# A change to a kernel

A Trainium2 kernel in raw Bass. Each change is traced through the code before it is run; then its result is given, and at the end why.

## The inputs

From the reference program:

~~~python
D_MODEL = 1024
BATCH = 1
SEQ = 1024
DEPTH = 2
DEC_BATCH = 8
DEC_SEQ = 8
PAST_LEN = 1024
PAGE_SIZE = 128
HEAD_DIM = 64
N_HEADS_A = 8
N_HEADS_B = 4
DIL_PAIRS = ((128, 1), (512, 4), (2048, 16))
WIN_MAX = 2048
Q_BLOCK = 128
ROPE_THETA = 500000.0
ROPE_DIM = HEAD_DIM // 4
A_W = N_HEADS_A * HEAD_DIM
B_W = N_HEADS_B * 2 * HEAD_DIM
D_IN = 3 * A_W + 3 * B_W
D_MIX = A_W + B_W
SPLITS = [A_W, 2 * A_W, 3 * A_W, 3 * A_W + B_W, 3 * A_W + 2 * B_W]
POOL_WINDOWS = (2, 4, 8, 16)
POOL_MAX = 16
POOL_STATE = POOL_MAX - 1
POOL_GROUP = D_MODEL // len(POOL_WINDOWS)
D_FF = -(-8 * D_MODEL // (3 * 256)) * 256
N_AB_LAYERS = (DEPTH + 1) // 2
N_POOL_LAYERS = DEPTH // 2
RMS_EPS = 1e-6
SUBLN_EPS = 1e-5
NEG = -1e30
kernel_name = 'hybrid_dilated_diff_pool_decoder_step'
_drawn_inputs = setup_inputs
def setup_inputs(seed: int = 0) -> dict:
    key = jax.random.key(seed)
    ks = jax.random.split(key, 24)
    f32 = jnp.float32
    n_pages = PAST_LEN // PAGE_SIZE
    n_phys = (5 * DEC_BATCH * n_pages + 3) // 4
    win = min(WIN_MAX, PAST_LEN)
    def nrm(k, shape, scale=1.0):
        return jax.random.normal(k, shape, f32) * scale
    perm = jax.random.permutation(ks[7], n_phys)[: DEC_BATCH * n_pages]
    page_table = perm.reshape(DEC_BATCH, n_pages).astype(jnp.int32)
    return {
        'x_prompt': nrm(ks[0], (BATCH, SEQ, D_MODEL)),
        'x_sample': nrm(ks[1], (DEC_BATCH, DEC_SEQ, D_MODEL)),
        'cache_k_b': nrm(ks[2], (N_AB_LAYERS, n_phys, PAGE_SIZE, N_HEADS_B, 2 * HEAD_DIM)),
        'cache_v_b': nrm(ks[3], (N_AB_LAYERS, n_phys, PAGE_SIZE, N_HEADS_B, 2 * HEAD_DIM)),
        'cache_win_k_a': nrm(ks[4], (N_AB_LAYERS, DEC_BATCH, win, N_HEADS_A, HEAD_DIM)),
        'cache_win_v_a': nrm(ks[5], (N_AB_LAYERS, DEC_BATCH, win, N_HEADS_A, HEAD_DIM)),
        'state_pool': nrm(ks[6], (N_POOL_LAYERS, DEC_BATCH, POOL_STATE, D_MODEL)),
        'page_table': page_table,
        'ln_mix': 1.0 + nrm(ks[8], (DEPTH, D_MODEL), 0.05),
        'ln_ffn': 1.0 + nrm(ks[9], (DEPTH, D_MODEL), 0.05),
        'ln_final': 1.0 + nrm(ks[10], (D_MODEL,), 0.05),
        'w_in': nrm(ks[11], (N_AB_LAYERS, D_MODEL, D_IN), D_MODEL ** -0.5),
        'w_out': nrm(ks[12], (N_AB_LAYERS, D_MIX, D_MODEL), D_MIX ** -0.5),
        'lambda_q1': nrm(ks[13], (N_AB_LAYERS, HEAD_DIM), 0.1),
        'lambda_k1': nrm(ks[14], (N_AB_LAYERS, HEAD_DIM), 0.1),
        'lambda_q2': nrm(ks[15], (N_AB_LAYERS, HEAD_DIM), 0.1),
        'lambda_k2': nrm(ks[16], (N_AB_LAYERS, HEAD_DIM), 0.1),
        'subln_g': 1.0 + nrm(ks[17], (N_AB_LAYERS, 2 * HEAD_DIM), 0.05),
        'pool_w': nrm(ks[18], (N_POOL_LAYERS, len(POOL_WINDOWS), POOL_GROUP, POOL_GROUP), POOL_GROUP ** -0.5),
        'pool_scale': 0.5 + nrm(ks[19], (N_POOL_LAYERS, D_MODEL), 0.05),
        'w_gate': nrm(ks[20], (DEPTH, D_MODEL, D_FF), D_MODEL ** -0.5),
        'w_up': nrm(ks[21], (DEPTH, D_MODEL, D_FF), D_MODEL ** -0.5),
        'w_down': nrm(ks[22], (DEPTH, D_FF, D_MODEL), D_FF ** -0.5),
    }
def setup_inputs(seed=0):
    import zlib
    import numpy as np
    out = dict(_drawn_inputs(seed))
    spreads = {}
    factors = {}
    for name, (base, spread) in spreads.items():
        noise = np.random.default_rng([zlib.crc32(name.encode()), seed]).standard_normal(out[name].shape)
        drawn = base * np.exp(spread * noise) if base else spread * noise
        out[name] = jnp.asarray(drawn.astype(out[name].dtype))
    for name, factor in factors.items():
        out[name] = (out[name] * factor).astype(out[name].dtype)
    return out
~~~

## The kernel

This version passes the check below. Parts that the changes do not touch are left out, as marked.

~~~python
from contextlib import ExitStack
import numpy as np
import concourse.bass as bass
from concourse import mybir
F32 = mybir.dt.float32
F32R = mybir.dt.float32r
I32 = mybir.dt.int32
ALU = mybir.AluOpType
ACT = mybir.ActivationFunctionType
AX = mybir.AxisListType
P = 128
D = 1024
KD = D // P
S = 1024
DB, T = 8, 8
NS = DB * T
NT = S + NS
NTILE = S // P
FF = 2816
PAIRS = FF // 256
CH = ((0, 364), (364, 364), (728, 360))
NC = len(CH)
CW = 364
PAST = 1024
PAGE = 128
# ... lines 26 to 31 stand in the diff
OFF = {}
W = 0
for _name, _n in (("ident", 128), ("cs", 9 * 32), ("maskA", 1024), ("maskB", 1024), ("decA", 1024), ("newA", 120),
                  ("newB", 120), ("comb0", 32), ("comb1", 32), ("corr", 64)):
    OFF[_name] = (W, _n)
    W += _n
CONST_W = W
def shape_constants():
    c = np.zeros((P, CONST_W), np.float32)
    def put(name, a):
        o, n = OFF[name]
        c[:a.shape[0], o:o + n] = a.reshape(a.shape[0], n)
    def times(off):
        return (((off >= 0) & (off <= 128)).astype(int) + ((off >= 0) & (off <= 512) & (off % 4 == 0))
                + ((off >= 0) & (off <= 2048) & (off % 16 == 0)))
    def log8(n):
        return np.where(n > 0, 8.0 * np.log(np.maximum(n, 1)), NEG).astype(np.float32)
    put("ident", np.eye(P, dtype=np.float32))
    inv = np.float32(500000.0) ** (-np.arange(8, dtype=np.float32) * np.float32(2.0) / np.float32(16))
    pos = np.zeros((9, P), np.float32)
    pos[:8] = np.arange(S).reshape(8, P)
# ... lines 53 to 71 left out
def build_step(nc, d):
    st = ExitStack()
    with st:
# ... lines 75 to 87 left out
        rest = at[0]
        def placed(name, off, shape, dt=F32):
            return nc.alloc_sbuf_tensor_at(name, shape, dt, offset=off)
        ws = [placed("ws0", rest, [P, 2, 2048], F32R), placed("ws1", rest + 32768, [P, 2, 2048], F32R),
              placed("ws2", rest + 49152, [P, 2, 2048], F32R)]
        wraw = placed("wraw", rest + 16384, [P, 2, 2048])
        hh = placed("hh", rest + 65536, [P, 2, 2, 2, NT], F32R)
        act_s = placed("act_s", rest + 100352, [P, 2, CW])
        act_h = placed("act_h", rest + 100352 + 2912, [P, 2, CW])
        nrm = rest + 106176 - 18880
# ... lines 98 to 100 left out
        xin = placed("xin", rest, [P, 3, D])
        grow = placed("grow", rest + 12288, [49, P])
        lamrow = placed("lamrow", rest + 12800, [1, 4, 64])
        lamtmp = placed("lamtmp", rest + 14080, [1, 2, 64])
        wp = placed("wp", rest, [P, 2, 2, KD, 512], F32R)
        wpraw = placed("wpraw", rest + 65536, [P, 2, 4, 512])
        tok = placed("tok", rest + 81920, [P, 3, 512])
        toks = placed("toks", rest + 88064, [NS, 6, 512])
        cs = placed("cs", rest + 100352, [P, 9, 32])
        rope = placed("rope", rest + 101504, [P, 2, 2, 128])
        osam = placed("osam", rest + 103552, [P, 2, 4, NS])
        kraw = placed("kraw", xn_at, [P, 2, 8, 512])
        vraw = placed("vraw", xn_at + 32768, [P, 2, 8, 512])
        q = rest
        dkT = placed("dkT", q, [P, 4, PAST])
        dse = placed("dse", q + 16384, [P, 2, PAST + NS])
        dpT = placed("dpT", q + 25088, [P, 2, 9, P])
        dom = placed("dom", q + 34304, [P, P])
        qblk = placed("qblk", q + 34816, [P, 2, DB, 4, 32])
        qcur = placed("qcur", q + 43008, [P, 2, 4, 32])
        knT = placed("knT", q + 44032, [P, 2, 4, NS])
        dmask = placed("dmask", q + 46080, [P, 2, PAST + NS])
        dnew = placed("dnew", q + 54784, [P, 2, 120])
        comb = placed("comb", q + 55744, [P, 3, 32])
        dmix = placed("dmix", q + 56128, [P, 2, 64])
        dstat = placed("dstat", q + 56640, [P, 2, 4])
        ptab = placed("ptab", q + 56704, [1, DB * NPAGE], I32)
# ... lines 128 to 138 stand in the diff
        pa = placed("pa", rest + 32768 + KD * PADW * 4, [P, 2, PADW])
        pf = placed("pf", rest + 32768 + (KD + 2) * PADW * 4, [P, NT])
        stin = placed("stin", rest + 32768 + KD * PADW * 4, [DB * STATE, D])
        corr = placed("corr", nrm - 256, [P, 4, 16])
        yf = placed("yf", xn_at, [P, KD, NT])
        yrow = placed("yrow", rest, [P, 3, D])
        prow = placed("prow", rest + 32768 + KD * PADW * 4, [P, 2, D])
        ps = st.enter_context(nc.psum_tensor("ps", [P, 8, 512], F32))
        pcomp = placed("pcomp", nrm, [P, KD, STATE * (DB + 1)])
        qs_dram = nc.dram_tensor("q_rows", [2, S, 512], F32, kind="Internal").ap()
        def sem(name):
            return st.enter_context(nc.semaphore(name))
        consts = d["consts"]
        def const(name, rows=P):
            o, n = OFF[name]
            return consts[0:rows, o:o + n]
        s_const = sem("s_const")
        s_xin = [sem(f"s_xin{i}") for i in range(3)]
        s_ones = sem("s_ones")
        s_xt = sem("s_xt")
# ... lines 159 to 167 left out
        s_tok = sem("s_tok")
# ... lines 169 to 171 left out
        s_sstore = sem("s_sstore")
# ... lines 173 to 188 left out
        s_pm = sem("s_pm")
        s_qkv = [sem(f"s_qkv{i}") for i in range(2)]
        s_qt, s_qte = sem("s_qt"), sem("s_qte")
        s_s, s_sm, s_nm, s_e, s_rd, s_p = (sem(n) for n in ("s_s", "s_sm", "s_nm", "s_e", "s_rd", "s_p"))
        s_tu, s_rdx, s_cmb, s_small = sem("s_tu"), sem("s_rdx"), sem("s_cmb"), sem("s_small")
# ... lines 194 to 235 left out
        def b_chunk(w):
            hd, c = divmod(w, 3)
            if c == 2:
                return osam[:, 1, hd], NS, S
            return ob[:, hd, c * 512:(c + 1) * 512], 512, c * 512
# ... lines 241 to 244 left out
            return it * 2 + (mix * 4 + half)
        def groups_before(pair):
            mix, it, half = pair
            return (it * 2 + half) * (12 if mix else 24) + (96 if mix else 0)
        def groups_through(mix, w):
            return sum((x // 2 + 4) // 4 for x in range(w + 1) if x % 2 or not mix)
        def prompt_loop(eng, start, body):
            start((0, 0, 0))
            with eng.Fori(0, 2) as it:
                body((0, it, 0), (0, it, 1), 16)
                body((0, it, 1), (0, it + 1, 0), it * 16 + 16)
            for it in range(2):
                body((1, it, 0), (1, it, 1), 32)
                body((1, it, 1), (1, 1, 0) if it == 0 else None, 32)
        def prompt_dve(dve):
            tt, ts, stt = dve.tensor_tensor, dve.tensor_scalar, dve.scalar_tensor_tensor
            def masked(pair, v, turned):
                u = number(pair) * 16 + v
                n = P * (v // 2 + 1)
                dve.wait_ge(s_s, u + 1)
# ... lines 265 to 279 stand in the diff
                    dve.wait_ge(s_rdx, (it * 2 + half) * 8 + (w // 2 + 1))
                    ts(st_[:, 3:4], st_[:, 0:1], small[:, 6:7], None, ALU.mult).then_inc(s_rd, 1)
# ... lines 282 to 289 stand in the diff
                mix, it, half = pair
                if mix and w % 2 == 0:
                    return
                jj, t0 = number(pair), groups_before(pair)
                i, s = w // 2, 0 if mix else w % 2
                if w == mix:
                    dve.wait_ge(s_pv, jj * 2)
                if w == 8 + mix:
                    dve.wait_ge(s_pv, jj * 2 + 1)
                t = groups_through(mix, w - 1)
                for k0 in range(0, i + 1, 4):
                    cnt = min(4, i + 1 - k0)
                    dve.wait_ge(s_tp, t0 + (t + 1))
                    dve.tensor_copy(pT[:, s, k0:k0 + cnt, (i % 4) * P:(i % 4) * P + P],
                                    ps[:, 4 + t % 2, 0:cnt * P].rearrange("p (k n) -> p k n", n=P)).then_inc(s_tpe, 1)
                    t += 1
            def low(pair, g):
                mix, it, half = pair
                if mix == 0:
                    dve.wait_ge(s_ohi, number(pair) * 2 + (g + 1))
                    o = xn[:, bass.ds(it * 2 + half, 1), :, g * 512:(g + 1) * 512].rearrange("p a q n -> p (a q) n")
# ... lines 311 to 336 stand in the diff
            def qk_out(pair, r):
                act.wait_ge(s_qt, number(pair) * 4 + (r + 1))
                dst = (qT, kT)[r // 2][:, (r % 2) * 512:(r % 2) * 512 + 512]
                act.activation(dst, ps[:, 6 + r % 2], ACT.Copy).then_inc(s_qte, 1)
# ... lines 341 to 348 stand in the diff
                dst = (ob[:, bass.ds(it * 2 + half, 1), g * 512:(g + 1) * 512] if mix else
                       xn[:, bass.ds(it * 2 + half, 1), 0, g * 512:(g + 1) * 512])
                act.activation(dst.rearrange("p a n -> p (a n)"), ps[:, 6 + g], ACT.Copy).then_inc(s_ohi, 1)
# ... lines 352 to 370 stand in the diff
            mm = pe.matmul
            def turn_qk(pair, rs, before=None):
                mix, it, half = pair
                jj = number(pair)
                for r in rs:
                    if r == 0:
                        pe.wait_ge(s_qkv[half], it * 48 + (48 + 96 * mix))
                        if before is not None:
                            pe.wait_ge(s_ohi, jj * 2 - 1)
                            pe.wait_ge(s_olo, 8 if before else jj * 2 - 1)
                    if r >= 2:
                        pe.wait_ge(s_qte, jj * 4 + (r - 1))
                    for i in range(4):
                        q_ = pe.transpose(ps[:, 6 + r % 2, i * P:(i + 1) * P], qkv[:, half, r // 2, 4 * (r % 2) + i], ident[:])
                    q_.then_inc(s_qt, 1)
            def scores(pair, v, first=False):
                jj = number(pair)
                i, s = v // 2, v % 2
                n = P * (i + 1)
                if v == 0:
                    pe.wait_ge(s_qte, jj * 4 + 4)
                if not first:
                    pe.wait_ge(s_sm, jj * 16 + (v - 1))
                h64 = slice(64 * s, 64 * s + 64)
                for a in range(0, n, 512):
                    w = min(512, n - a)
                    q_ = mm(ps[:, 2 * s + a // 512, 0:w], qT[h64, i * P:(i + 1) * P], kT[h64, a:a + w], start=True, stop=True)
                q_.then_inc(s_s, 1)
            def turn_p(pair, w):
                mix, it, half = pair
                if mix and w % 2 == 0:
                    return
                i, t0, t = w // 2, groups_before(pair), groups_through(mix, w - 1)
                if mix:
# ... lines 405 to 411 stand in the diff
                        pe.wait_ge(s_tpe, t0 + (t - 1))
                    else:
                        pe.wait_ge(s_tpe, t0)
                    for k in range(k0, k0 + cnt):
                        q_ = pe.transpose(ps[:, 4 + t % 2, (k - k0) * P:(k - k0 + 1) * P], src[:, k * P:(k + 1) * P], ident[:])
                    q_.then_inc(s_tp, 1)
                    t += 1
            def values(pair, g, more=False):
                mix, it, half = pair
                jj = number(pair)
                pe.wait_ge(s_ohi, jj * 2)
                pe.wait_ge(s_olo, 8 if mix else jj * 2)
                pe.wait_ge(s_qte, jj * 4 + (8 if more else 4))
                pe.wait_ge(s_tpe, groups_before(pair) + groups_through(mix, 7 + 8 * g))
                nk = 4 * (g + 1)
                for kt in range(nk):
                    q0 = max(0, kt - 4 * g) * P
                    for s in range(1 if mix else 2):
                        rows = slice(0, P) if mix else slice(64 * s, 64 * s + 64)
                        q_ = mm(ps[rows, 6 + g, q0:512], qkv[:, half, 2, kt, rows], pT[:, s, kt, q0:512],
                                start=(kt == 0), stop=(kt == nk - 1))
# ... lines 433 to 457 stand in the diff
            return ps[:, 4 + j % 2].rearrange("p (k n) -> p k n", n=P)
        def sample_cols(row):
            return row[:, 16 + S:PADW].rearrange("p (b t) -> p b t", t=24)
        def by_sample(row):
            return row.rearrange("p (b t) -> p b t", t=T)
        KINDS = ("gate", "up", "down")
        TWOS = (PAIRS - 1) // 2
        @block.sync
        def _(sp):
            sp.dma_start(ident[:], const("ident")).then_inc(s_const, 16)
            for i in range(9):
                n = P if i < 8 else NS
                if i >= 3:
                    sp.wait_ge(s_xt, i - 2)
                src = d["x_prompt"][0, i * P:(i + 1) * P] if i < 8 else d["x_sample"].rearrange("b t n -> (b t) n")
                sp.dma_start(xin[0:n, i % 3], src).then_inc(s_xin[i % 3], 16)
                if i == 1:
                    for name, r0, rows in (("ln_mix", 0, 16), ("ln_ffn", 16, 16), ("ln_final", 32, 8), ("pool_scale", 40, 8),
                                           ("subln_g", 48, 1)):
                        src = d[name] if name == "ln_final" else d[name].rearrange("l n -> (l n)")
                        sp.dma_start(grow[r0:r0 + rows], src.rearrange("(k p) -> k p", p=P)).then_inc(s_const, 16)
                    for j, name in enumerate(("lambda_q1", "lambda_k1", "lambda_q2", "lambda_k2")):
                        sp.dma_start(lamrow[:, j], d[name]).then_inc(s_const, 16)
            w_in = d["w_in"][0].rearrange("(k p) n -> p k n", p=P)
            for m in range(12):
                g, half = divmod(m, 2)
                if m >= 2:
                    sp.wait_ge(s_plo, m - 1)
                sp.dma_start(wpraw[:, m % 2], w_in[:, 4 * half:4 * half + 4, g * 512:(g + 1) * 512]).then_inc(s_praw[m % 2], 16)
                if m == 1:
                    sp.wait_ge(s_xlo, 24)
                    sp.wait_ge(s_xhi, 24)
                    sp.dma_start(cs[:], const("cs").rearrange("p (i c) -> p i c", i=9)).then_inc(s_cs, 16)
            sp.wait_ge(s_tok, 54)
            sp.wait_ge(s_rope, 36)
            for name, dst in (("decA", dmask[:, 0, 0:PAST]), ("newA", dnew[:, 0]), ("newB", dnew[:, 1]), ("comb0", comb[:, 0]),
                              ("comb1", comb[:, 1])):
                sp.dma_start(dst, const(name)).then_inc(s_dc, 16)
            sp.dma_start(ptab[:], d["page_table"].rearrange("b n -> (b n)").rearrange("(a n) -> a n", a=1)).then_inc(s_pt, 16)
            sp.wait_ge(s_pt, 16)
            def load_window(b, raw, name, s):
                sp.dma_start(raw[:, 0], d[name][0, b].rearrange("(p j) h n -> p j (h n)", j=8)).then_inc(s[0], 16)
            def load_pages(pages, raw, name, s):
                for j, page in enumerate(pages):
                    sp.dma_start(raw[:, 1, j], d[name][0, bass.ds(page, 1)].rearrange("a p h n -> p (a h n)")).then_inc(s[1], 16)
            def page_numbers(b):
                return [sp.value_load(ptab[0:1, bass.ds(b * NPAGE + j, 1)], min_val=0, max_val=NPHYS - 1) for j in range(NPAGE)]
            load_window(0, kraw, "cache_win_k_a", s_dk)
            load_window(0, vraw, "cache_win_v_a", s_dv)
            pages = page_numbers(0)
            load_pages(pages, kraw, "cache_k_b", s_dk)
            load_pages(pages, vraw, "cache_v_b", s_dv)
            turned, used = (sp.alloc_register(n) for n in ("turned", "used"))
            for r in (turned, used):
                sp.reg_mov(r, 0)
            with sp.Fori(0, DB - 1) as b:
                pages = page_numbers(b + 1)
                for paged, names in enumerate((("cache_win_k_a", "cache_win_v_a"), ("cache_k_b", "cache_v_b"))):
                    sp.reg_add(turned, turned, 8)
                    sp.reg_add(used, used, 1)
                    n_turned, n_used = (sp.snap(r) for r in (turned, used))
                    for raw, name, s, done, n in ((kraw, names[0], s_dk, s_dtr, n_turned), (vraw, names[1], s_dv, s_dpv, n_used)):
                        sp.wait_ge(done, n)
                        if paged:
                            load_pages(pages, raw, name, s)
                        else:
                            load_window(b + 1, raw, name, s)
            sp.wait_ge(s_dos, 2 * DB)
            for i, n in enumerate((16, 16, 16)):
                sp.wait_ge(s_store[i], 16 * n)
            for mix in range(2):
                if mix:
                    sp.wait_ge(s_sm, 64)
                sp.dma_start(pmask[:], const("maskB" if mix else "maskA")).then_inc(s_pm, 16)
                kn, vn = ("o_kb_p", "o_vb_p") if mix else ("o_wk_p", "o_wv_p")
                srcs = (qs_dram[mix].rearrange("(i p) n -> p i n", p=P),
                        d[kn][0, 0].rearrange("(i p) h n -> p i (h n)", p=P),
                        d[vn][0, 0].rearrange("(i p) h n -> p i (h n)", p=P))
                for j in range(4):
                    if 4 * mix + j >= 2:
                        sp.wait_ge(s_pv, 2 * (4 * mix + j - 1))
                    for a in range(3):
                        sp.dma_start(qkv[:, j % 2, a], srcs[a][:, :, j * P:(j + 1) * P]).then_inc(s_qkv[j % 2], 16)
            sp.wait_ge(s_ol, 13)
            def load(kind, layer, b, n, slot):
                if not (isinstance(n, int) and n < 2):
                    sp.wait_ge(s_wlo, n - 1)
                k = {"down": 2, "pool": 8}.get(kind, 8)
                sp.dma_start(wraw[:, slot].rearrange("p (k n) -> p k n", k=k), unit_src(kind, layer, b)).then_inc(s_raw[slot], 16)
            for u in range(4):
                load("out", 0, u, u, u % 2)
            for layer in range(2):
# ... lines 550 to 553 left out
                with sp.Fori(0, (PAIRS - 1) // 2) as i:
# ... lines 555 to 559 left out
                if layer == 0:
                    load("pool", 0, 0, 37, 1)
                    sp.wait_ge(s_acc, FFN_A[0] + PAIRS * ADD_PER)
                    sp.dma_start(corr[:], const("corr").rearrange("p (g n) -> p g n", g=4)).then_inc(s_corr, 16)
                    sp.dma_start(stin[:], d["state_pool"][0].rearrange("b t n -> (b t) n")).then_inc(s_st, 16)
        @block.gpsimd
        def _(pool):
            for g in range(6):
# ... lines 568 to 582 left out
                if g in (4, 5):
                    dst = d["o_kb_s" if g == 4 else "o_vb_s"][0].rearrange("b t h n -> (b t) (h n)")
                    pool.dma_start(dst, toks[:, g]).then_inc(s_sstore, 16)
                if g in (1, 2):
                    dst = d["o_wk_s" if g == 1 else "o_wv_s"][0].rearrange("b t h n -> b t (h n)")
                    for b in range(DB):
                        pool.dma_start(dst[b, PAST - T:PAST], toks[b * T:(b + 1) * T, g]).then_inc(s_sstore, 16)
            pool.wait_ge(s_sstore, 16 * (2 + 2 * DB))
            def move_window(b):
                for src, dst in (("cache_win_k_a", "o_wk_s"), ("cache_win_v_a", "o_wv_s")):
                    a, o = (d[n][0, bass.ds(b, 1)].rearrange("a t h n -> (a t) (h n)") for n in (src, dst))
                    pool.dma_start(o[0:PAST - T], a[T:PAST]).then_inc(s_win, 16)
            for mix in range(2):
                with pool.Fori(0, 2) as it:
                    for half in range(2):
                        pool.wait_ge(s_pm, 16 * (mix + 1))
                        move_window(it * 2 + (mix * 4 + half))
                        for v in range(16):
                            if mix and v % 2:
                                continue
                            u = it * 32 + (mix * 64 + half * 16 + v)
                            n = P * (v // 2 + 1)
                            pool.wait_ge(s_rd, u + 1)
                            buf = sm[:, v % 4, 0:n]
                            pool.tensor_tensor(buf, buf, pstat[:, v % 4, 3:4].to_broadcast([P, n]), ALU.mult).then_inc(s_p, 1)
            pool.wait_ge(s_win, 32 * DB)
            pool.wait_ge(s_prow, 2)
            pool.dma_start(d["o_pl_p"][0, 0], prow[0:STATE, 0]).then_inc(s_pout, 16)
            pool.dma_start(d["o_pl_s"][0].rearrange("b t n -> (b t) n"), prow[0:DB * STATE, 1]).then_inc(s_pout, 16)
            pool.wait_ge(s_pout, 32)
            for i in range(9):
                n = P if i < 8 else NS
                pool.wait_ge(s_oe, i + 1)
                dst = d["o_y_p"][0, i * P:(i + 1) * P] if i < 8 else d["o_y_s"].rearrange("b t n -> (b t) n")
                pool.dma_start(dst, yrow[0:n, i % 3]).then_inc(s_out[i % 3], 16)
            for i in range(3):
                pool.wait_ge(s_out[i], 48)
        @block.scalar
        def _(act):
            for i in range(9):
                n = P if i < 8 else NS
                act.wait_ge(s_xt, i + 1)
                act.activation(x[:, :, i * P:i * P + n], T2(i % 2, n), ACT.Copy).then_inc(s_x, 1)
            act.wait_ge(s_lam, 2)
            act.activation(small[0:1, 2:4], small[0:1, 0:2], ACT.Exp).then_inc(s_lamv, 1)
            def norm(r):
                for k in range(KD):
# ... lines 630 to 639 left out
                for c, (c0, cn) in enumerate(CH):
                    act.activation(rstd[:, c0:c0 + cn], ps[:, c, 0:cn], ACT.Sqrt, bias=small[:, 8:9], scale=1.0 / D).then_inc(s_rt, 1)
# ... lines 642 to 682 left out
            def dec_act(b, m, last=False):
                dd = b * 2 + m
                first = isinstance(dd, int) and dd == 0
                act.wait_ge(s_dnm, dd + 1)
                act.activation(dse[:, m], dse[:, m], ACT.Exp, bias=dstat[:, m, 1:2], scale=0.125,
                               accum_out=dstat[:, m, 2:3]).then_inc(s_de, 1)
                if not first:
# ... lines 690 to 693 left out
                if not first:
# ... lines 695 to 698 left out
            with act.Fori(1, DB - 1) as b:
                dec_act(b, 0)
                dec_act(b, 1)
            dec_act(DB - 1, 0)
            dec_act(DB - 1, 1, True)
            out_rows(2 * DB - 1)
            to_osam(DB - 1, 1)
            prompt_act(act)
            act.activation(xn[:, 0:4, 0, S:NT], osam[:, 0], ACT.Copy).then_inc(s_oh, 1)
            for w in range(13):
                if w < 12:
                    if w >= 2:
                        act.wait_ge(s_oss, w - 1)
                    src, n, _ = b_chunk(w)
                    act.wait_ge(s_ohi, 16)
                    act.activation(osq[:, w % 2, 0:n], src, ACT.Square).then_inc(s_osq, 1)
                if w >= 1:
                    src, n, _ = b_chunk(w - 1)
                    act.wait_ge(s_oss, w)
                    act.activation(orms[:, w - 1, 0:n], ps[:, (w - 1) % 2, 0:n], ACT.Sqrt, bias=small[:, 9:10],
                                   scale=1.0 / P).then_inc(s_ort, 1)
            for w in range(12):
                src, n, t0 = b_chunk(w)
                act.wait_ge(s_osc, w + 1)
                act.activation(xn[:, 4 + w // 3, 0, t0:t0 + n], src, ACT.Copy).then_inc(s_oh, 1)
# ... lines 724 to 726 left out
            def ffn_hi(layer, b, kinds, par=0):
                for kind in kinds:
                    if kind == "down":
                        act.wait_ge(s_acc, b * ADD_PER + FFN_A[layer])
                    elif isinstance(b, int) and b == 0:
# ... lines 732 to 735 left out
            def hidden(layer, b, par):
                g0 = b * GU_PER + FFN_G[layer]
                first = isinstance(b, int) and b == 0
                act.wait_ge(s_acc, FFN_A[layer] if first else b * ADD_PER + (FFN_A[layer] - ADD_PER))
                for n in range(GU_PER + 1):
                    if n < GU_PER:
                        act.wait_ge(s_gu, g0 + (n + 1))
                        if not (first and layer == 0 and n < 2):
# ... lines 744 to 751 left out
                    if n == 2 and not first:
# ... lines 753 to 784 left out
            act.activation(prow[0:DB * STATE, 1], R2(1, DB * STATE), ACT.Copy).then_inc(s_prow, 1)
# ... lines 786 to 794 left out
        def _(dve):
            tt, ts, stt = dve.tensor_tensor, dve.tensor_scalar, dve.scalar_tensor_tensor
# ... lines 797 to 800 left out
            for j in range(2):
                dve.tensor_tensor_reduce(lamtmp[:, j], lamrow[:, 2 * j], lamrow[:, 2 * j + 1], 1.0, 0.0, ALU.mult, ALU.add,
# ... lines 803 to 808 left out
            ts(small[0:1, 4:5], small[0:1, 10:11], LAM0, None, ALU.add).then_inc(s_small, 1)
            dve.wait_ge(s_lamb, 1)
            dve.tensor_copy(small[:, 5:6], ps[:, 7, 0:1]).then_inc(s_small, 1)
            ts(small[:, 6:7], ps[:, 7, 0:1], -1.0, None, ALU.mult).then_inc(s_small, 1)
            dve.wait_ge(s_gains, 1)
            ts(small[:, 7:8], gains[:, 48:49], 1.0 - LAM0, None, ALU.mult).then_inc(s_small, 1)
            dve.wait_ge(s_small, 5)
            def norm(r):
# ... lines 817 to 822 left out
                if r == 2:
                    pieces = ((0, 364), (364, 364), (728, 296), (S, NS))
# ... lines 825 to 832 left out
                for c, (c0, cn) in enumerate(pieces):
                    dve.wait_ge(s_rstd, NC * r + min(c, 2) + 1)
                    for k in range(KD):
                        f = c * KD + k
                        src, rs = x[:, k, c0:c0 + cn], rstd[:, c0:c0 + cn]
# ... lines 838 to 841 left out
                        elif r == 4:
                            dst = yf[:, k, c0:c0 + cn]
                        elif c < 3:
                            dst = yp[:, k, 16 + c0:16 + c0 + cn]
                        else:
                            dst, src, rs = sample_cols(yp[:, k])[:, :, 16:24], by_sample(src), by_sample(rs)
                        stt(dst, src, gains[:, GAIN[r] + k:GAIN[r] + k + 1], rs, ALU.mult, ALU.mult).then_inc(s_xf, 1)
# ... lines 849 to 863 left out
            for g in range(6):
                for i in range(9 if g in ROPE0 else 0):
# ... lines 866 to 872 left out
                    tt(co, r16, cs[0:n, i:i + 1, 0:16].to_broadcast([n, 8, 16]), ALU.mult).then_inc(s_ropeP, 1)
                    tt(si, r16, cs[0:n, i:i + 1, 16:32].to_broadcast([n, 8, 16]), ALU.mult).then_inc(s_ropeP, 1)
                    dve.wait_ge(s_ropeP, 2 * c + 2)
                    tt(r16[:, :, 0:8], co[:, :, 0:8], si[:, :, 8:16], ALU.subtract)
                    tt(r16[:, :, 8:16], co[:, :, 8:16], si[:, :, 0:8], ALU.add).then_inc(s_rope, 1)
# ... lines 878 to 883 left out
            stt(comb[:, 2], comb[:, 1], small[:, 6:7], comb[:, 0], ALU.mult, ALU.add).then_inc(s_cmbd, 1)
# ... lines 885 to 901 left out
            def dec_dve(b, m, final):
# ... lines 903 to 906 left out
                dve.tensor_tensor_reduce(dse[:, m], ps[:, 0:3].rearrange("p a n -> p (a n)")[:, 0:PAST + NS], dmask[:, m], 1.0,
                                         -3.0e38, ALU.add, ALU.max, dstat[:, m, 0:1]).then_inc(s_dsm, 1)
                dve.wait_ge(s_dsm, dd + 1)
                ts(dstat[:, m, 1:2], dstat[:, m, 0:1], -0.125, None, ALU.mult).then_inc(s_dnm, 1)
# ... lines 911 to 918 left out
                ts(*mix_w, dstat[:, m, 3:4], None, ALU.mult).then_inc(s_dmx, 1)
# ... lines 920 to 925 left out
            with dve.Fori(0, DB - 1) as b:
                dec_dve(b, 0, False)
                dec_dve(b, 1, False)
            dec_dve(DB - 1, 0, True)
            dec_dve(DB - 1, 1, True)
            prompt_dve(dve)
            dve.wait_ge(s_oh, 1)
            tt(xn[:, 0:4, 1, S:NT], osam[:, 0], xn[:, 0:4, 0, S:NT].bitcast(F32), ALU.subtract).then_inc(s_ol, 1)
            for w in range(13):
                if w < 12:
                    src, n, _ = b_chunk(w)
# ... lines 937 to 939 left out
                    stt(src, src, small[:, 7:8], orms[:, w, 0:n], ALU.mult, ALU.mult).then_inc(s_osc, 1)
                if w >= 1:
                    src, n, t0 = b_chunk(w - 1)
                    dve.wait_ge(s_oh, w + 1)
                    o = xn[:, 4 + (w - 1) // 3, :, t0:t0 + n]
                    tt(o[:, 1], src, o[:, 0].bitcast(F32), ALU.subtract).then_inc(s_ol, 1)
# ... lines 946 to 950 left out
            def add(a, idx, scale=None):
# ... lines 952 to 955 left out
                if scale is None:
                    tt(dst, ps[:, 4 + idx % 4, 0:cn], dst, ALU.add).then_inc(s_added, 1)
                else:
                    stt(dst, ps[:, 4 + idx % 4, 0:cn], scale, dst, ALU.mult, ALU.add).then_inc(s_added, 1)
            def hidden(layer, b, par):
                g0 = b * GU_PER + FFN_G[layer]
                first = isinstance(b, int) and b == 0
                for n in range(GU_PER + 1):
                    if n < GU_PER:
                        dve.wait_ge(s_silu, g0 + (n + 1))
                        if not (first and layer == 0 and n < 2):
                            dve.wait_ge(s_hlo, g0 + (n - 1))
                        cn = CH[n % NC][1]
                        tt(act_h[:, n % 2, 0:cn], act_s[:, n % 2, 0:cn], ps[:, 2 * (n % 2) + 1, 0:cn], ALU.mult).then_inc(s_h, 1)
# ... lines 970 to 975 left out
                    if n == 3 and not first:
                        ffn_lo(layer, b - 1, "down", 1 - par)
            def adds(layer, b, splits=()):
                for idx in range(ADD_PER):
                    add(b * ADD_PER + (FFN_A[layer] + idx), idx)
# ... lines 981 to 1003 left out
            for idx in range(ADD_PER):
                add(idx, idx)
# ... lines 1006 to 1010 left out
            dve.memset(yp[:, :, 16 + S:PADW].rearrange("p k (b t) -> p k b t", t=24)[:, :, :, 0:1], 0.0).then_inc(s_pz, 1)
            dve.wait_ge(s_stt, 1)
            for a in range(2):
                src = ps[:, 4 + a].rearrange("p (k n) -> p k n", n=P)[:, :, 0:DB * STATE]
                for k in range(4):
                    dve.tensor_copy(sample_cols(yp[:, 4 * a + k])[:, :, 1:16], src[:, k].rearrange("p (b t) -> p b t", t=STATE)).then_inc(s_yp, 1)
# ... lines 1017 to 1020 left out
            dve.tensor_copy(pcomp[:, :, 0:STATE], yp[:, :, 1 + S:16 + S])
# ... lines 1022 to 1025 left out
            for k in range(KD):
                g = k // 2
                src = yp[:, k]
# ... lines 1029 to 1031 left out
                for e in range(g + 1):
# ... lines 1033 to 1036 left out
                    tt(dst[:, lead:PADW], src[:, lead:PADW], src[:, lead - step:PADW - step], ALU.add).then_inc(s_lvl, 1)
                    level += 1
                    src = dst
                    lead += 2 * step
                dve.wait_ge(s_lvl, level)
                tt(src[:, 16:32], src[:, 16:32], corr[:, g], ALU.mult).then_inc(s_lvl, 1)
# ... lines 1043 to 1045 left out
                stt(pf[:, 0:S], src[:, 16:16 + S], w, yp[:, k, 16:16 + S], ALU.mult, ALU.subtract)
                stt(by_sample(pf[:, S:NT]), sample_cols(src)[:, :, 16:24], w, sample_cols(yp[:, k])[:, :, 16:24],
                    ALU.mult, ALU.subtract).then_inc(s_pf, 1)
# ... lines 1049 to 1051 left out
            for idx in range(ADD_PER):
                kk = idx // NC
                add(PAIRS * ADD_PER + FFN_A[0] + idx, idx, gains[:, 40 + kk:41 + kk])
# ... lines 1055 to 1057 left out
        def _(pe):
# ... lines 1059 to 1087 left out
            for g in range(6):
                pe.wait_ge(s_plo, 2 * g + 2)
                for i in range(9):
# ... lines 1091 to 1097 left out
                    elif m < 3:
                        pe.wait_ge(s_rt, 3)
                    elif m >= 6:
# ... lines 1101 to 1110 left out
            def dec_transposes(b, m):
                dd = b * 2 + m
                first = isinstance(b, int) and b == 0 and m == 0
                pe.wait_ge(s_dk[m], (b + 1) * (128 if m else 16))
                for j in range(8):
                    if not (first and j < 2):
# ... lines 1117 to 1162 left out
            def dec_step(b, m, last=False):
                dd = b * 2 + m
                nxt = (b + 1, 0) if m else (b, 1)
                if not last:
                    dec_transposes(*nxt)
# ... lines 1168 to 1170 left out
                if not last:
                    dec_scores(*nxt)
# ... lines 1173 to 1177 left out
            with pe.Fori(1, DB - 1) as b:
                dec_step(b, 0)
                dec_step(b, 1)
            dec_step(DB - 1, 0)
            dec_step(DB - 1, 1, True)
            dec_combine(2 * DB - 1, 1)
# ... lines 1184 to 1204 left out
            def hidden(layer, b):
                g0 = b * GU_PER + FFN_G[layer]
                first = isinstance(b, int) and b == 0
                pe.wait_ge(s_wlo, unit_of(layer, "up", b) + 1)
                for n in range(GU_PER):
                    j, c = divmod(n, NC)
                    if first and j == 0:
                        f0 = 24 * (1 + layer) + 8 * (c + 1)
                        pe.wait_ge(s_xlo, f0)
                    if not (first and layer == 0 and n < 2):
                        pe.wait_ge(s_h, g0 + (n - 1))
                    elif n == 0:
# ... lines 1217 to 1242 left out
            for k in range(KD):
                q_ = pe.transpose(ps[:, 4 + k // 4, (k % 4) * P:(k % 4) * P + DB * STATE], stin[:, k * P:(k + 1) * P], ident[0:120, 0:120])
# ... lines 1245 to 1248 left out
            for k in range(KD):
                pe.transpose(R2(0, STATE)[:, k * P:(k + 1) * P], pcomp[:, k, 0:STATE], ident[:])
                q_ = pe.transpose(R2(1, DB * STATE)[:, k * P:(k + 1) * P], pcomp[:, k, STATE:], ident[:])
# ... lines 1252 to 1276 left out
_OUTS = [("o_y_p", (1, S, D)), ("o_y_s", (DB, T, D)),
         ("o_kb_p", (1, 1, S, 4, 128)), ("o_vb_p", (1, 1, S, 4, 128)),
         ("o_kb_s", (1, DB, T, 4, 128)), ("o_vb_s", (1, DB, T, 4, 128)),
         ("o_wk_p", (1, 1, S, 8, 64)), ("o_wv_p", (1, 1, S, 8, 64)),
         ("o_wk_s", (1, DB, PAST, 8, 64)), ("o_wv_s", (1, DB, PAST, 8, 64)),
         ("o_pl_p", (1, 1, STATE, D)), ("o_pl_s", (1, DB, STATE, D))]
# ... lines 1283 to 1300 left out
~~~

## The check

Each version is built for the chip and then run in the instruction-level simulator with its race detector on. The run must end, and the outputs must be finite and agree with the reference within bounds. A version can fail by a data race, a semaphore race, a deadlock, NaN or inf, wrong values, a read of memory that it has not written, or a refusal by the build. The simulator fills memory that was never written with NaN and refuses most reads of bytes that still belong to an earlier tile.

## Change 1, to the kernel above

~~~diff
--- before.py
+++ after.py
@@ -26,6 +26,7 @@
 NPAGE = PAST // PAGE
 NPHYS = 80
 NEG = -1e30
+RING, LAG = 8, 3
 LAM0 = 0.2
 PADW = 16 + S + DB * 24
 STATE = 15
@@ -128,11 +129,11 @@
         qkv = placed("qkv", rest, [P, 2, 3, 8, 128])
         qT = placed("qT", rest + 24576, [P, S])
         kT = placed("kT", rest + 28672, [P, S])
-        sm = placed("sm", rest + 32768, [P, 4, S])
-        pT = placed("pT", rest + 49152, [P, 2, 8, 512])
-        ob = placed("ob", rest + 65536, [P, 4, S])
-        pmask = placed("pmask", rest + 81920, [P, S])
-        pstat = placed("pstat", rest + 86016, [P, 4, 4])
+        sm = placed("sm", rest + 32768, [P, RING, S])
+        pT = placed("pT", rest + 65536, [P, 2, 8, 512])
+        ob = placed("ob", rest + 81920, [P, 4, S])
+        pmask = placed("pmask", rest + 98304, [P, S])
+        pstat = placed("pstat", rest + 102400, [P, RING, 4])
         osq = placed("osq", rest + 24576, [P, 2, 512])
         orms = placed("orms", rest + 32768, [P, 12, 512])
         yp = placed("yp", rest + 32768, [P, KD, PADW])
@@ -265,15 +266,15 @@
                 if turned is not None:
                     dve.wait_ge(s_tp, turned)
                 dve.memset(small[:, 11:12], 0.0)
-                st_ = pstat[:, v % 4]
-                dve.tensor_tensor_reduce(sm[:, v % 4, 0:n], ps[:, 2 * (v % 2):2 * (v % 2) + 2].rearrange("p a n -> p (a n)")[:, 0:n],
+                st_ = pstat[:, v % RING]
+                dve.tensor_tensor_reduce(sm[:, v % RING, 0:n], ps[:, 2 * (v % 2):2 * (v % 2) + 2].rearrange("p a n -> p (a n)")[:, 0:n],
                                          pmask[:, S - n:S], 1.0, -3.0e38, ALU.add, ALU.max, st_[:, 0:1]).then_inc(s_sm, 1)
                 dve.wait_ge(s_sm, u + 1)
                 ts(st_[:, 1:2], st_[:, 0:1], -0.125, None, ALU.mult).then_inc(s_nm, 1)
             def weight(pair, w):
                 mix, it, half = pair
                 u = number(pair) * 16 + w
-                st_ = pstat[:, w % 4]
+                st_ = pstat[:, w % RING]
                 dve.wait_ge(s_e, u + 1)
                 if mix and w % 2:
                     dve.reciprocal(st_[:, 0:1], st_[:, 2:3]).then_inc(s_rdx, 1)
@@ -282,8 +283,8 @@
                     dve.wait_ge(s_rd, u + 1)
                     dve.wait_ge(s_p, (it * 2 + half) * 8 + (64 + w // 2 + 1))
                     n = P * (w // 2 + 1)
-                    first = sm[:, (w - 1) % 4, 0:n]
-                    stt(first, sm[:, w % 4, 0:n], st_[:, 3:4], first, ALU.mult, ALU.add).then_inc(s_cmb, 1)
+                    first = sm[:, (w - 1) % RING, 0:n]
+                    stt(first, sm[:, w % RING, 0:n], st_[:, 3:4], first, ALU.mult, ALU.add).then_inc(s_cmb, 1)
                 else:
                     dve.reciprocal(st_[:, 3:4], st_[:, 2:3]).then_inc(s_rd, 1)
             def gather(pair, w):
@@ -311,26 +312,28 @@
                     tt(o[:, 1], ps[:, 6 + g], o[:, 0].bitcast(F32), ALU.subtract).then_inc(s_olo, 1)
             def start(pair):
                 dve.wait_ge(s_pm, 16)
-                masked(pair, 0, None)
-                masked(pair, 1, None)
-                weight(pair, 0)
+                for v in range(LAG):
+                    masked(pair, v, None)
+                    if v:
+                        weight(pair, v - 1)
             def body(pair, nxt, masks):
                 mix, t0 = pair[0], groups_before(pair)
-                for v in range(2, 16):
-                    masked(pair, v, t0 if v < 4 else t0 + groups_through(mix, v - 3 if mix and v % 2 == 0 else v - 4))
+                for v in range(LAG, 16):
+                    masked(pair, v, t0 if v < RING else t0 + groups_through(mix, v - RING + int(mix and v % 2 == 0)))
                     weight(pair, v - 1)
-                    gather(pair, v - 2)
+                    gather(pair, v - LAG)
                     if v == 14:
                         low(pair, 0)
                 if nxt:
                     dve.wait_ge(s_pm, masks)
-                    masked(nxt, 0, t0 + groups_through(mix, 13 if mix else 12))
-                weight(pair, 15)
-                gather(pair, 14)
-                if nxt:
-                    masked(nxt, 1, t0 + groups_through(mix, 13))
-                    weight(nxt, 0)
-                gather(pair, 15)
+                for v in range(LAG):
+                    if nxt:
+                        masked(nxt, v, t0 + groups_through(mix, v + 16 - RING + int(mix and v % 2 == 0)))
+                    if v == 0:
+                        weight(pair, 15)
+                    elif nxt:
+                        weight(nxt, v - 1)
+                    gather(pair, 16 - LAG + v)
                 low(pair, 1)
             prompt_loop(dve, start, body)
         def prompt_act(act):
@@ -341,8 +344,8 @@
             def exponentials(pair, v):
                 n = P * (v // 2 + 1)
                 act.wait_ge(s_nm, number(pair) * 16 + (v + 1))
-                act.activation(sm[:, v % 4, 0:n], sm[:, v % 4, 0:n], ACT.Exp, bias=pstat[:, v % 4, 1:2],
-                               scale=0.125, accum_out=pstat[:, v % 4, 2:3]).then_inc(s_e, 1)
+                act.activation(sm[:, v % RING, 0:n], sm[:, v % RING, 0:n], ACT.Exp, bias=pstat[:, v % RING, 1:2],
+                               scale=0.125, accum_out=pstat[:, v % RING, 2:3]).then_inc(s_e, 1)
             def out(pair, g):
                 mix, it, half = pair
                 act.wait_ge(s_pv, number(pair) * 2 + (g + 1))
@@ -352,19 +355,19 @@
             def start(pair):
                 for r in range(4):
                     qk_out(pair, r)
-                exponentials(pair, 0)
-                exponentials(pair, 1)
+                for v in range(LAG):
+                    exponentials(pair, v)
             def body(pair, nxt, masks):
-                for v in range(2, 16):
+                for v in range(LAG, 16):
                     exponentials(pair, v)
-                    if v == 13:
+                    if v == 12:
                         out(pair, 0)
                     if v >= 14 and nxt:
                         qk_out(nxt, 2 * (v - 14))
                         qk_out(nxt, 2 * (v - 14) + 1)
                 if nxt:
-                    exponentials(nxt, 0)
-                    exponentials(nxt, 1)
+                    for v in range(LAG):
+                        exponentials(nxt, v)
                 out(pair, 1)
             prompt_loop(act, start, body)
         def prompt_pe(pe):
@@ -405,7 +408,7 @@
                     pe.wait_ge(s_cmb, (it * 2 + half) * 8 + (i + 1))
                 else:
                     pe.wait_ge(s_p, number(pair) * 16 + (w + 1))
-                src = sm[:, (w - mix) % 4]
+                src = sm[:, (w - mix) % RING]
                 for k0 in range(0, i + 1, 4):
                     cnt = min(4, i + 1 - k0)
                     if t >= 2:
@@ -433,25 +436,23 @@
                 q_.then_inc(s_pv, 1)
             def start(pair):
                 turn_qk(pair, range(4))
-                scores(pair, 0, True)
-                scores(pair, 1, True)
+                for v in range(LAG):
+                    scores(pair, v, v < 2)
             def body(pair, nxt, masks):
                 mix = pair[0]
-                for v in range(2, 16):
+                for v in range(LAG, 16):
                     scores(pair, v)
-                    if v == 10 + mix:
+                    if v == 8 + LAG:
                         values(pair, 0)
                     if v == 15 and nxt:
                         turn_qk(nxt, (0, 1), mix)
-                    turn_p(pair, v - 2)
+                    turn_p(pair, v - LAG)
                 if nxt:
                     turn_qk(nxt, (2, 3))
-                turn_p(pair, 14)
-                if nxt:
-                    scores(nxt, 0)
-                turn_p(pair, 15)
-                if nxt:
-                    scores(nxt, 1)
+                for v in range(LAG):
+                    turn_p(pair, 16 - LAG + v)
+                    if nxt:
+                        scores(nxt, v)
                 values(pair, 1, nxt is not None)
             prompt_loop(pe, start, body)
         def TK(j):
~~~

### Trace

1. Hunks in order.
 - `RING, LAG = 8, 3` are new.
 - The layout changes: `sm` gets 8 slots, and `pT`, `ob`, `pmask` and `pstat` move up.
 - DVE `masked` and `weight` index `sm` and `pstat` by `% RING`, semaphores unchanged.
 - DVE `start` and `body` use distance LAG and new `s_tp` counts.
 - ACT `exponentials` uses RING; `out(pair, 0)` moves to v == 12.
 - PE `turn_p` reads `% RING`; `scores`, `values` and `turn_p` are re-ordered around LAG (banks 0 to 7).
 - No hunk falls in the gpsimd block.

2. Layout in bytes past `rest`.
 - `sm`: 32768 + 8*4096 = 65536.
 - `pT` is 2*8*512*4 = 32768, so 65536 to 98304.
 - `ob`: 81920 to 98304, the upper half of `pT`. The old placing had the same overlap (49152 to 81920 against 65536). Only `mix` 0 uses `pT` index s = 1 and only `mix` 1 writes `ob`, after waiting on `s_pv`.
 - `pmask`: 98304 to 102400. `pstat`: 128 bytes to 102528.
 - `osam` starts at 103552, so it is not hit.
 - `orms` (32768 to 57344) now lies inside `sm`. It is written after `act.wait_ge(s_ohi, 16)`, which follows the last `s_pv`, hence the last transposes. That closes.

3. Which earlier buffers lie under the new places?
 - `tok`: 81920 to 88064.
 - `toks = placed("toks", rest + 88064, [NS, 6, 512])`: 88064 to 100352, slot g at 88064 + 2048*g. Slot 5 is 98304 to 100352.
 - `cs`: 100352 to 101504; `rope`: 101504 to 103552.
 - The old `pmask` (81920 to 86016) and `pstat` (86016 to 86080) lay only over `tok`. The new `pmask` lies over `toks[:, 5]`, `cs` and part of `rope`.

4. Is the `pmask` load ordered after each of those?
 - `cs` and `rope`: sync waits `s_rope` 36 and later `s_dos`; the rope products feed the `s_rope` increments. Closed.
 - `toks[:, 5]`: in `if g in (4, 5)` gpsimd issues `pool.dma_start(dst, toks[:, g]).then_inc(s_sstore, 16)`. That DMA reads the bytes until `s_sstore` has its increments.
 - The one printed wait is `pool.wait_ge(s_sstore, 16 * (2 + 2 * DB))`, 288, on gpsimd. Sync waits `s_tok` 54 (production of rows), `s_dos` 16 and the three `s_store`, then issues `sp.dma_start(pmask[:], ...)`.

5. Could gpsimd pass its knowledge to sync by another route?
 - After its 288 wait it goes straight to `pool.wait_ge(s_pm, 16 * (mix + 1))`, which waits on this very DMA. `s_win` and `s_p` come after that, so no printed signal from gpsimd follows the 288 wait and precedes the first `pmask` load.
 - `s_dos` comes from the decode, which may read `toks`, but finishing those reads does not order the gpsimd store's read.
 - The Trainium skill's DMA page says that only the full completion semaphore tells that a DMA is done, and that nothing orders DMAs across the 16 engines. The two DMAs also sit on different issuing queues.
 - Some decode lines that might wait on `s_sstore` are left out. The printed ones show none, and the old layout needed none there: its next use of the `toks` bytes, by `sq` and `rstd`, came after the `s_p` chain.
 - Finding: the write of `pmask` at 98304 to 100352 is unordered with the store's read of `toks[:, 5]`.

6. The `s_tp` counts.
 - First pair, mix 0, v = 8: t0 + groups_through(0, 0) = 1, the transpose of tile 0, which held slot 0. v = 15: tile 7 is done.
 - Tail v = 0, 1, 2: through tiles 8, 9, 10, whose slots are 0, 1, 2.
 - v = 3 to 7 wait t0, all of the previous pair.
 - Mix 1: tile v = 8 waits through 1, because the pair (0, 1) leaves through slot 0 at w = 1. The tail gives 9, 9, 11. Reuse closes.

7. Deadlock?
 - PE start issues scores 0, 1, 2; the third waits `s_sm` 1. DVE interleaves masked 0, 1, weight 0, masked 2, weight 1, and ACT runs exponentials 0 to 2.
 - Middle, v = 11: PE issues scores 11, then `values(pair, 0)`, which waits for gather 7, done by DVE at v = 10, then transposes tile 8. Gather 8 needs that `s_pv`. ACT `out` at v = 12 needs the same one; DVE `low` follows at 14.
 - At 15 PE's `turn_qk(nxt, (0, 1))` needs `low(pair, 0)`, whose preceding gather 11 needs transpose 11, issued at PE v = 14.
 - Tail: PE alternates transposes 13, 14, 15 with scores 0, 1, 2 of the next pair before `values(pair, 1)`. DVE masks 0, 1, 2 between gathers 13, 14, 15. Across the change to mix 1, `s_pm` 32 follows `s_sm` 64, which is met before the tail. No cycle.

8. Who else touches `sm`?
 - Gpsimd keeps `buf = sm[:, v % 4, 0:n]` and `pstat[:, v % 4, 3:4]`.
 - At v = 4 DVE writes the reciprocal to `pstat` slot 4 and PE reads `sm` slot 4, while gpsimd scales slot 0 by slot 0's factor and increments `s_p` to 5. Slots 4 to 7 stay unnormalised exponentials for tiles 4 to 7 and 12 to 15.
 - Mix 1 likewise combines an unscaled first tile with a scaled second one.

9. Does the stray write race too?
 - At v = 4 it follows `s_rd` 5, from DVE's v = 5, after gather 1 had shown tile 0's transposes complete.
 - It precedes masked 8, because gather 4 at v = 7 needed `s_tp`, which needed `s_p` 5.
 - At v = 12 it precedes the next pair's masked 0, through gather 12 in mix 0 and through weight 13's `s_p` wait in mix 1.
 - So this is not a race. On its first trip it also reads slot 0 beyond the 128 columns just written, bytes that still belong to the decode phase's buffers, and the simulator refuses most such reads.

10. Forecast. Two faults stand. The unordered `pmask` load over `toks[:, 5]` is met earlier, before the prompt loop, and the race detector needs only the missing order, not bad timing. A data race is expected first, with wrong values the alternative if a left-out wait covers the store.

Verdict before the run: it fails with a data race (chance of passing: 2 in 100).

### Result

The version failed with a data race.

~~~text
RaceCondition: Single-core race (core 0)
WRITE(pmask_97) without proper synchronization with prior op READ(toks_72) that updates s_sstore to 288, but this WRITE only waited on s_sstore >= 272. Both are SDMA packets (numbered per (queue, engine) ring, over the whole run, in the order their producers registered them): prior is packets on SWDGE queue 0 (qPoolDynamic) engines 0,1,2,3,4,5,6,7,8,9,10,11,12,13,14,15 (#65 on engine 0); current is packets on HWDGE queue of SP (qSPDynamicHW) engines 0,1,2,3,4,5,6,7,8,9,10,11,12,13,14,15 (#182 on engine 0): different DMA queues, and nothing but a waited semaphore orders packets across queues. R [cut]
Prior Instruction I-803 :  PL DMACopy wait:S[s_tok]>=54 out=[dt.float32@o_vb_s_set:[[512, 64], [1, 512]]] in=[dt.float32@toks_72_set+2560:[[3072, 64], [1, 512]]] queue=qPoolDynamic mode=Copy oob_is_err=True cce_op=AluOpType.bypass single_packet=False ant_dge_precooked=False  update:S[s_sstore]+=16
Current Instruction I-499 :  SP DMACopy wait:S[s_store2]>=256 out=[dt.float32@pmask_97_set:[[1024, 128], [1, 1024]]] in=[dt.float32@consts_set+416:[[3856, 128], [1, 1024]]] queue=qSPDynamicHW mode=Copy oob_is_err=True cce_op=AluOpType.bypass single_packet=False ant_dge_precooked=True  update:S[s_pm]+=16
~~~

## Trying a fix

Step 5 found it: I-803 stores `toks[:, 5]` and raises `s_sstore` from 272 to 288; I-499 writes `pmask` knowing only 272. The message is cut after that. Sync needs the full count itself. Step 8's stale `% 4` in gpsimd needs `% RING`.

~~~diff
--- before.py
+++ after.py
@@ -525,4 +525,5 @@
                             load_window(b + 1, raw, name, s)
             sp.wait_ge(s_dos, 2 * DB)
+            sp.wait_ge(s_sstore, 16 * (2 + 2 * DB))
             for i, n in enumerate((16, 16, 16)):
                 sp.wait_ge(s_store[i], 16 * n)
@@ -605,6 +606,6 @@
                             n = P * (v // 2 + 1)
                             pool.wait_ge(s_rd, u + 1)
-                            buf = sm[:, v % 4, 0:n]
-                            pool.tensor_tensor(buf, buf, pstat[:, v % 4, 3:4].to_broadcast([P, n]), ALU.mult).then_inc(s_p, 1)
+                            buf = sm[:, v % RING, 0:n]
+                            pool.tensor_tensor(buf, buf, pstat[:, v % RING, 3:4].to_broadcast([P, n]), ALU.mult).then_inc(s_p, 1)
             pool.wait_ge(s_win, 32 * DB)
             pool.wait_ge(s_prow, 2)
~~~

The 18 printed stores give 288, and none of them needs anything that sync issues after the new wait, so the first `pmask` load follows them without a cycle. With `% RING` gpsimd scales the slot that `s_rd` announces, so the outputs should agree. The remaining risk is a left-out reader under the moved `ob`, `pT` or `pmask`, such as the norm buffers; a pass is likely. Chance of passing: 85 in 100.

The patched version deadlocked.

~~~text
DeadlockException: Deadlock detected!
simulate(): machine quiescent with 20 timeline(s) still parked — deadlock:
  Core 0: DVE waits for an instruction of its own.
  The program has branches, so an instruction said to be still to come may never run.
  Core 0: DVE is stuck at I-4086 (TensorScalarPtr, kernel.py:282): s_rdx (Sem185) is 1 and must be >= 2. DVE I-4108 (Reciprocal, ke
~~~

### A second try, on top of the first

The first fault is gone; a deadlock it hid now shows in the prompt loop. `prompt_loop` passes `(0, it + 1, 0)` as `nxt`. At `it` = 1 that is number 4, really pair (1, 0, 0), but its code is built with `mix` = 0. The old tail ran only `weight(nxt, 0)`, alike in both mixes. With `LAG` 3 the tail also runs `weight(nxt, 1)`, so tile 1 is weighted without its `s_rdx` and `s_cmb` increments. Tile 3 then raises `s_rdx` to 1 and waits for 2, as at I-4086. The message is cut at I-4108. Tile 1 must be weighted where `mix` is known: at the head of `body`, for every pair, so `start` drops it too.

~~~diff
--- before.py
+++ after.py
@@ -315,8 +315,9 @@
                 for v in range(LAG):
                     masked(pair, v, None)
-                    if v:
+                    if v == 1:
                         weight(pair, v - 1)
             def body(pair, nxt, masks):
                 mix, t0 = pair[0], groups_before(pair)
+                weight(pair, 1)
                 for v in range(LAG, 16):
                     masked(pair, v, t0 if v < RING else t0 + groups_through(mix, v - RING + int(mix and v % 2 == 0)))
@@ -332,6 +333,6 @@
                     if v == 0:
                         weight(pair, 15)
-                    elif nxt:
-                        weight(nxt, v - 1)
+                    elif nxt and v == 1:
+                        weight(nxt, 0)
                     gather(pair, 16 - LAG + v)
                 low(pair, 1)
~~~

Each pair now weights tiles 0 to 15 once, in order, and `s_rdx`, `s_cmb` and `s_rd` reach their counts. Nothing in the tail waits for tile 1's weight: `masked` 2 and `low(pair, 1)` need only scores, exponentials and the previous pair's values, and `turn_p` of tile 1 comes at v = 4. The other tail calls on `nxt` use numbers that agree across the mix change. A later race in left-out lines remains possible. Chance of passing: 84 in 100.

The patched version passed the check.

The runs bear out that the wait on `s_sstore` ends the first race and that weighting tile 1 in `body` ends the deadlock; the patched version was not run on a chip. No run tested the two `% RING` lines alone. The patch cures the faults and keeps `RING` and `LAG`. It gives up one tile's lead: the next pair's tile 1 is weighted only after `low(pair, 1)`. The second try's "need only" leaves out `s_tp`: `masked` 2 also waits for transposes of the previous pair, which do not need tile 1's weight either.

## Why change 1 failed

A waited completion semaphore orders packets across DMA queues, and the queues themselves do not; the message says so, and the Trainium skill on DMA agrees. Before the change `pmask` lay over `tok` and missed `toks`, so the first load needed no wait on the sample stores. A chip could be harmed too, with mask values reaching `o_vb_s`, since nothing orders the two transfers there; not run.

The deadlock has another rule. Code emitted once inside a `Fori` body serves each trip, so what it emits for the next pair has to suit the pair after the last trip as well. There the counts continue correctly into the second mix, but the Python branch on `mix` is already fixed. Before the change only tile 0 was weighted across that border, and an even tile takes the same branch in both mixes.

The trace in hindsight. The forecast of a data race was right. Steps 3 to 5 decided it. Step 5 left open whether an unprinted line waits on the stores; the message settles that the order known to SP stops one store short.

Step 7 is false where it ends with "No cycle". It checked `s_pm` and `s_sm` across the change to mix 1, but not that the loop's tail is built for mix 0 when it weights the next pair's tile 1. Step 10's "Two faults stand" therefore misses a third one, which showed once the race was gone. Its alternative of wrong values is false too: with the store covered, the read in step 9 of bytes that still belong to the decode phase's buffers would have stopped the run before any outputs were compared.

Steps 8 and 9 named the stale `% 4` on gpsimd. The patched version uses `% RING` there; the wrong values were not seen in a run, since the failing version stopped at the race.

To carry over. When a buffer moves within a hand-placed SBUF region, list the earlier buffers now under it in bytes, including those that outgoing DMAs still read, and check that the engine issuing the first write waits for their full completion count. A wait on another engine counts only if a later signal carries it over. When a pipeline is deepened, check each call for the next item at the last trip of a loop, where that item may need another branch.
